# A change to a kernel

A Trainium2 kernel in Tile. Each change is traced through the code before it is run; then its result is given, and at the end why.

## The inputs

From the reference program:

~~~python
D_MODEL = 1024
BATCH = 1
SEQ = 1024
DEPTH = 2
CTX_LEN = 256
GRID_W = 64
N_MIXERS = 4
MLP_HIDDEN = 4 * D_MODEL
N_MOD = 6
NORM_EPS = 1e-6
NEG_INF = -1e30
ATTN_HEADS = 16
ATTN_KV_HEADS = 4
ATTN_GROUP = ATTN_HEADS // ATTN_KV_HEADS
HEAD_DIM = D_MODEL // ATTN_HEADS
WINDOW = 128
ATTN_BLOCK = 128
ROPE_BASE = 10000.0
ROPE_AXIS_DIM = HEAD_DIM // 2
ROPE_FREQS = ROPE_AXIS_DIM // 2
GLA_HEADS = 4
GLA_KEY_DIM = D_MODEL // 2
GLA_VAL_DIM = D_MODEL
GLA_DK = GLA_KEY_DIM // GLA_HEADS
GLA_DV = GLA_VAL_DIM // GLA_HEADS
GLA_GATE_RANK = 16
GLA_TAU = 16.0
SCAN_CHUNK = 64
RWKV_HEAD_SIZE = 64
RWKV_HEADS = D_MODEL // RWKV_HEAD_SIZE
RWKV_DECAY_RANK = 64
RWKV_AAA_RANK = 64
RWKV_GATE_RANK = 128
RWKV_LN_EPS = 64e-5
L2_EPS = 1e-12
HGRN_EXPAND = 128
HGRN_HEADS = D_MODEL // HGRN_EXPAND
HGRN_FORGET_DIM = HGRN_HEADS * HGRN_EXPAND
HGRN_IN_DIM = D_MODEL // HGRN_HEADS
N_ATTN_LAYERS = (DEPTH + 3) // N_MIXERS
N_GLA_LAYERS = (DEPTH + 2) // N_MIXERS
~~~

The reference program's inputs, by name, type and shape:

~~~text
x: float32 [1, 1024, 1024]
c: float32 [1, 1024]
ctx: float32 [1, 256, 1024]
c_ctx: float32 [1024]
w_mod: float32 [2, 1024, 6144]
b_mod: float32 [2, 6144]
g_pre_mix: float32 [2, 1024]
g_post_mix: float32 [2, 1024]
g_pre_mlp: float32 [2, 1024]
g_post_mlp: float32 [2, 1024]
w_mlp_in: float32 [2, 1024, 4096]
w_mlp_out: float32 [2, 4096, 1024]
attn_w_qkv: float32 [1, 1024, 1536]
attn_w_o: float32 [1, 1024, 1024]
attn_sink: float32 [1, 16]
gla_w_in: float32 [1, 1024, 3072]
gla_w_gate_down: float32 [1, 2, 1024, 16]
gla_w_gate_up: float32 [1, 2, 16, 512]
gla_gate_bias: float32 [1, 2, 512]
gla_g_norm: float32 [1, 256]
gla_w_o: float32 [1, 1024, 1024]
rwkv_mix: float32 [0, 6, 1024]
rwkv_w_rkv: float32 [0, 3, 1024, 1024]
rwkv_w0: float32 [0, 2, 1024]
rwkv_w_down: float32 [0, 2, 1024, 64]
rwkv_w_up: float32 [0, 2, 64, 1024]
rwkv_a0: float32 [0, 2, 1024]
rwkv_a_down: float32 [0, 2, 1024, 64]
rwkv_a_up: float32 [0, 2, 64, 1024]
rwkv_g_down: float32 [0, 1024, 128]
rwkv_g_up: float32 [0, 128, 1024]
rwkv_k_k: float32 [0, 1024]
rwkv_k_a: float32 [0, 1024]
rwkv_r_k: float32 [0, 16, 64]
rwkv_ln_w: float32 [0, 1024]
rwkv_ln_b: float32 [0, 1024]
rwkv_w_o: float32 [0, 1024, 1024]
hgrn_w_in: float32 [0, 1024, 3072]
hgrn_w_f: float32 [0, 2, 1024, 1024]
hgrn_lb: float32 [2, 1024]
hgrn_g_norm: float32 [0, 128]
hgrn_w_o: float32 [0, 1024, 1024]
~~~

## The kernel

This version passes the check below. Parts that the changes do not touch are left out, as marked.

~~~python
import heapq
import math
from contextlib import ExitStack
import numpy as np
import concourse.bass as bass
import concourse.tile as tile
from concourse import mybir
from concourse.masks import make_identity
F32 = mybir.dt.float32
F32R = mybir.dt.float32r
AF = mybir.ActivationFunctionType
ALU = mybir.AluOpType
PSUM = bass.MemoryType.PSUM
DRAM = bass.MemoryType.DRAM
P = 128
D = 1024
KT = D // P
SEQ = 1024
CTX = 256
NC_T = CTX // P
NL_T = SEQ // P
NT = NC_T + NL_T
HID = 4096
HEADS = 16
KVH = 4
HD = 64
GRID_W = 64
EPS = 1e-6
# ... lines 29 to 31 left out
DV = 256
# ... lines 33 to 39 left out
        self.kb, self.groups = kb, groups
        self.at = {i: (g, n) for g, grp in enumerate(groups) for n, i in enumerate(grp)}
        self.slots = [None] * len(groups)
# ... lines 43 to 50 left out
    def pieces(self, i):
        g, n = self.at[i]
        sl = self.alloc(g)
        per = KT // len(sl[0])
        ts = slice(P * n, P * (n + 1))
        return [(per * j, per * (j + 1), sl[0][j][:, :, ts], sl[1][j][:, :, ts]) for j in range(len(sl[0]))]
    def group(self, g, k):
        sl = self.slots[g]
        per = KT // len(sl[0])
        return tuple(sl[part][k // per][:, k % per, :] for part in range(2))
    def tile(self, i, k):
        g, n = self.at[i]
        return tuple(a[:, P * n : P * (n + 1)] for a in self.group(g, k))
# ... lines 64 to 66 left out
    def at(self, t, f):
        heapq.heappush(self.items, (max(t, self.now), self.n, f))
        self.n += 1
# ... lines 70 to 74 left out
class MlpIn:
    def __init__(self, kb, l, halves, ctx):
        self.kb, self.l, self.halves, self.ctx = kb, l, halves, ctx
        self.at = {i: (h, n) for h, tiles in enumerate(halves) for n, i in enumerate(tiles)}
        self.raw, self.ops = {}, {}
# ... lines 80 to 89 left out
        ts = slice(P * n, P * (n + 1))
        kb.modulated(xn, self.l, 1, kb.stream(i), put=lambda k: self.quarter(h, k // 4)[k % 4 // 2][:, k % 2, ts])
# ... lines 92 to 100 left out
        kb, raw = self.kb, self.raw
# ... lines 102 to 107 left out
    def apart(self, j, c):
        src = self.raw[{1: (0, 0), 2: (0, 1), 3: (0, 1), 4: (1, 1), 5: (0, 0), 6: "M", 7: (1, 0)}[j]][c]
        hi, lo = (self.kb.u((P, 2, 512), F32R, f"o{j}{p}") for p in "hl")
        self.kb.split(src, hi, lo)
        self.ops.setdefault(j, []).extend((hi[:, k, :], lo[:, k, :]) for k in range(2))
class Weights:
    def __init__(self, one):
        self.one, self.got = one, []
    def load(self, n=1):
        for _ in range(min(n, KT - len(self.got))):
            self.got.append(self.one(len(self.got)))
    def __getitem__(self, k):
        self.load(k + 1 - len(self.got))
        return self.got[k]
class Backbone:
# ... lines 123 to 128 stand in the diff
        self.hp = es.enter_context(tc.tile_pool(name="hp", bufs=6))
        self.pp = es.enter_context(tc.tile_pool(name="pp", bufs=1, space=PSUM))
        self.dp = es.enter_context(tc.tile_pool(name="dp", bufs=1, space=DRAM))
    def nm(self, s):
        self.n += 1
        return f"{s}_{self.n}"
    def u(self, shape=(P, 1024), dt=F32, s="u"):
        free = int(np.prod(shape[1:]))
        tl = self.up.tile([P, 1024], dt, tag="u", name=self.nm(s))
        if len(shape) == 4:
            return tl[:, :free].rearrange("p (a b c) -> p a b c", a=shape[1], b=shape[2])
        if len(shape) == 3:
            return tl[:, :free].rearrange("p (a b) -> p a b", a=shape[1])
        return tl[:, :free]
    def half(self, s="h", dt=F32):
        return self.hp.tile([P, 512], dt, tag="half", name=self.nm(s))
    def small(self, w, s="sm"):
        return self.sm.tile([P, w], F32, tag=f"s{w}", name=self.nm(s), bufs=12 if w == 2 else 6)
    def const(self, shape, s, dt=F32, tag=None):
# ... lines 148 to 153 stand in the diff
        self.nc.scalar.copy(hi, src)
        self.nc.vector.tensor_tensor(lo, src, hi.bitcast(F32), op=ALU.subtract)
    def weight(self, srcs, s="w"):
        raw = self.u(s=s + "r")
        for sl, ap in srcs:
            dst = raw[sl] if not callable(sl) else sl(raw)
            self.nc.sync.dma_start(dst, ap)
        hi, lo = self.u(dt=F32R, s=s + "h"), self.u(dt=F32R, s=s + "l")
        self.split(raw, hi, lo)
        return hi, lo
    def sums(self, c, out, a, b, op):
        (self.nc.gpsimd if c else self.nc.vector).tensor_tensor(out, a, b, op=op)
    def mm3(self, out, a, b, start, stop, onto=False):
        mm = self.nc.tensor.matmul
        mm(out, a[0], b[0], start=start, stop=False, skip_group_check=onto)
        mm(out, a[0], b[1], start=False, stop=False, skip_group_check=onto)
        mm(out, a[1], b[0], start=False, stop=stop, skip_group_check=onto)
    def rms(self, x, junk):
        ss = self.small(1, "ss")
        self.nc.scalar.activation(junk, x, AF.Square, accum_out=ss)
        return self.rstd(ss, 1, 1.0 / D)
# ... lines 175 to 191 left out
        rows = self.half("rows")[:40, :P]
# ... lines 193 to 217 left out
    def mod_sums(self, vectors):
        nc, t = self.nc, self.t
        units = [(l, j, k) for l, j in vectors for k in range(KT)]
        def load(n):
            l, j, k = units[n]
            raw = self.u(s="wm")
            nc.sync.dma_start(raw, t["w_mod"][l, P * k : P * (k + 1), D * j : D * (j + 1)])
            return raw
        raw = load(0)
        for n, (l, j, k) in enumerate(units):
            streams = range(2 if l == 0 or j < 2 else 1)
            if k == 0:
                acc = [self.u(s="ma") for _ in streams]
# ... lines 231 to 239 left out
            if k == KT - 1:
                self.mod_gate(l, j // 3, acc) if j % 3 == 2 else self.mod_columns(l, j, acc)
        yield
    def mod_columns(self, l, j, acc):
        nc = self.nc
        which = j // 3
        out = self.const([P, 2, KT], f"{'SG'[j % 3]}{l}{which}")
# ... lines 247 to 253 stand in the diff
                nc.vector.tensor_reduce(
                    out=col[:, 4 * q : 4 * (q + 1)], in_=pt.rearrange("p (c k) -> p c k", c=4), op=ALU.add,
                    axis=mybir.AxisListType.X,
                )
            nc.vector.tensor_tensor(col, col, self.bcol[:, l, KT * j : KT * (j + 1)], op=ALU.add)
            if j % 3 == 1:
                c0 = 16 * which + 8 * l
                nc.vector.scalar_tensor_tensor(col, col, 1.0, self.cols[:, c0 : c0 + KT], ALU.add, ALU.mult)
        self.pre.setdefault((l, which), [None, None])[1 - j % 3] = out
    def mod_gate(self, l, which, acc):
        nc, t = self.nc, self.t
# ... lines 265 to 271 stand in the diff
                cs = slice(512 * h, 512 * (h + 1))
                nc.sync.dma_start(bias[r : r + 32, :], t["b_mod"][l, c0 : c0 + D][cs].partition_broadcast(32))
                nc.sync.dma_start(gain[r : r + 32, :], t[key][l, cs].partition_broadcast(32))
                nc.tensor.matmul(
                    ps[r : r + 32, :], self.ones, acc[s % len(acc)][:, cs], start=True, stop=True, tile_position=(0, r)
                )
        gm = self.const([P, 512], f"gm{which}")
        nc.vector.tensor_tensor(gm, ps, bias, op=ALU.add)
        nc.vector.tensor_tensor(gm, gm, gain, op=ALU.mult)
        self.gm[l, which] = gm
    def mod_first(self):
        nc = self.nc
        G, S = (self.const([P, 2, KT], f"{n}00") for n in "GS")
# ... lines 285 to 288 left out
        def load(c):
            wm = [self.u((P, KT, P), s="wm") for _ in range(2)]
            for j in range(2):
                nc.sync.dma_start(wm[j], w[:, :, D * j + P * c : D * j + P * (c + 1)])
            return wm
        def step(c, wm):
            ps = self.ps1("mod")
# ... lines 296 to 305 left out
        def turn(c, m):
# ... lines 307 to 314 left out
            nc.vector.scalar_tensor_tensor(
                S[:, :, c], pc[:, 32:34], self.bcol[:, 0, c : c + 1], even[:, 0:2], ALU.add, ALU.add
            )
        return load, step, turn
    def gate_rows(self, l, which, s):
        nc = self.nc
        gm = self.gm[l, which]
# ... lines 322 to 328 stand in the diff
    def normed(self, x, junk=None):
        nc = self.nc
        xn = self.u(s="xn") if junk is None else x
        if junk is not None:
            x3 = x.rearrange("p (a b) -> p a b", a=junk.shape[1])
        r = self.rms(x, xn) if junk is None else self.rms(x3, junk)
        nc.vector.tensor_scalar(xn, x, r, None, ALU.mult)
        return xn
# ... lines 337 to 344 stand in the diff
            h = None if put else self.half("h").rearrange("p (k t) -> p k t", k=4)
            for k in range(4):
                kk = 4 * q + k
                to = put(kk) if put else h[:, k, :]
                src = pt[:, P * k : P * (k + 1)]
                sc, sh = G[:, s, kk : kk + 1], S[:, s, kk : kk + 1]
# ... lines 351 to 362 left out
        nc.vector.tensor_tensor(o, y, grow, op=ALU.mult)
# ... lines 364 to 368 left out
        src = t["ctx"][0, P * i : P * (i + 1), :] if i < NC_T else t["x"][0, P * (i - NC_T) : P * (i - NC_T + 1), :]
# ... lines 370 to 401 left out
        a, wq = h.tile(i, k), self.wq[k]
# ... lines 403 to 406 left out
    def first_tiles(self, xs, h, pre):
        nc = self.nc
        load, step, turn = self.mod_first()
        self.wq, self.wkv = [], []
        wm = [load(0)]
        xT = [self.u((P, 4, 2 * P), s="xT") for _ in range(2)]
        junk = h.alloc(0)[0][0]
        xn = [self.normed(xs.pop(0), junk) for _ in range(2)]
# ... lines 415 to 423 left out
        G, S = self.pre[0, 0]
# ... lines 425 to 469 left out
        st = {}
# ... lines 471 to 501 left out
        st = {}
        halves = (slice(0, 64), slice(64, 128))
# ... lines 504 to 522 left out
        def half(ap, i):
            v = ap.rearrange("p (g two f) -> p g two f", two=2, f=16)[:, :, i, :]
            return v.rearrange("p (h a) f -> p h a f", a=2)
# ... lines 526 to 530 left out
        x1, x2 = half(x, 0), half(x, 1)
        t3 = self.half("t3")[:, :w]
        nc.gpsimd.tensor_tensor(tmp(t3), x1, tab(1), op=ALU.mult)
        t1, t2 = self.half("t1")[:, :w], self.half("t2")[:, :w]
        nc.vector.tensor_tensor(tmp(t1), x1, tab(0), op=ALU.mult)
        nc.vector.tensor_tensor(tmp(t2), x2, tab(1), op=ALU.mult)
        nc.gpsimd.tensor_tensor(x2, x2, tab(0), op=ALU.mult)
        nc.vector.tensor_tensor(x1, tmp(t1), tmp(t2), op=ALU.subtract)
        nc.gpsimd.tensor_tensor(x2, x2, tmp(t3), op=ALU.add)
    def block(self, i):
        if i < NC_T:
            return 0, 0, CTX, self.mask[:, 384:640], list(range(NC_T))
        b = i - NC_T
        k0, k1 = max(b - 1, 0), min(b + 2, NL_T)
        nloc = P * (k1 - k0)
        if b == NL_T - 1:
            mask = self.mask.rearrange("p (a k) -> p a k", a=2)[:, :, 0:256]
        else:
            mask = self.mask[:, 384 - nloc : 640]
        return k0, k1, nloc + CTX, mask, [NC_T + k for k in range(k0, k1)] + list(range(NC_T))
    def scores(self, i, p, i4, qs):
        nc = self.nc
        k0, k1, w, mask, _ = self.block(i)
        off = 768 - w
        ps = [self.ps2("sc") for _ in range(2)]
# ... lines 556 to 568 left out
        nm, sums, den = self.small(2, "nm"), self.small(2, "sum"), self.small(2, "den")
        probs = []
        st = {"probs": probs, "nm": nm, "sums": sums, "den": den, "c0": c0}
# ... lines 572 to 582 left out
        nc.gpsimd.tensor_tensor(den, den, sums, op=ALU.add)
# ... lines 584 to 597 left out
        dst = self.u((P, 2, 512), s="pT")
        res = {}
        for c, part in enumerate(parts):
# ... lines 601 to 634 left out
        pairs = [(i, p, i4) for i in range(NT) for p in range(2) for i4 in range(4)]
# ... lines 636 to 672 left out
    def out_proj(self, o, wo, between):
        py = self.ps2("y")
        for k in range(KT):
            for n in range(2):
                sl = slice(512 * n, 512 * (n + 1))
                self.mm3(py[:, sl], (o[0][:, k, :], o[1][:, k, :]), (wo[k][0][:, sl], wo[k][1][:, sl]), k == 0, k == KT - 1)
            if k == KT // 2 - 1:
                between()
        return py
# ... lines 682 to 694 stand in the diff
        st = [{} for _ in range(n)]
        order = [(m, j) for j in (1, 2, 6, 7) for m in range(g)]
        for m in range(g):
            order += [(m, 5), (m, 4), (m, 3)] if m < g - 1 else [(m, 5), (g, 2), (m, 4), (g, 1), (m, 3)]
        for m in range(g, n):
            order += [(m, 6), (m, 5), (m, 7), (m + 1, 2), (m, 3), (m + 1, 1), (m, 4)]
        order = [(m, j) for m, j in order if m < n]
        if x.ctx:
# ... lines 703 to 709 left out
            order = full
        def load(m):
            s = st[m]
            s["r"] = [self.u((P, KT, P), s="wi") for _ in range(2)]
            for a, r in enumerate(s["r"]):
                c0 = P * (2 * m + a)
                nc.sync.dma_start(r, w_in[:, c0 : c0 + P].rearrange("(k p) n -> p k n", p=P))
            s["b"] = {11: s["r"][0][:, 0:4, :], 21: s["r"][0][:, 4:8, :], 12: s["r"][1][:, 0:4, :], 22: s["r"][1][:, 4:8, :]}
        def apart(m, j):
            s = st[m]
            src = s["M"] if j in (4, 6) else s["b"][{1: 11, 2: 21, 8: 12, 7: 12, 5: 11, 3: 22}[j]]
            op = self.u((P, 2, 4, P), F32R, f"wi{j}")
            self.split(src, op[:, 0], op[:, 1])
            s[j] = [(op[:, 0, k, :], op[:, 1, k, :]) for k in range(4)]
        def sums(m, j):
            s = st[m]
            b = s["b"]
            if j == 2:
                s["M"] = self.half("M").rearrange("p (k n) -> p k n", k=4)
            m2 = s.get("M")
            out, p, q, op = {
                3: (b[12], b[22], b[12], ALU.subtract),
                2: (m2, b[12], b[11], ALU.add),
                1: (b[11], b[22], m2, ALU.subtract),
                4: (m2, b[21], m2, ALU.subtract),
# ... lines 735 to 746 stand in the diff
                ph = self.half_bank("px")[:, :CTX]
                ops = s[1] + s[2] if j == "x0" else s[8] + s[3]
                for k in range(KT):
                    self.mm3(ph, ops[k], x.ctx.group(0, k), k == 0, k == KT - 1)
                s[j] = ph
                return
            bank = {5: "pc", 3: "pc", 2: "pb"}.get(j, "pa")
# ... lines 754 to 757 left out
            onto = j in (6, 7, 4, 3)
            for k in range(4):
                self.mm3(s[bank], s[j][k], x.ops[j][k], k == 0 and not onto, k == 3, onto)
        def after(m, j):
# ... lines 762 to 768 left out
            done = s.setdefault("done", set())
# ... lines 770 to 773 left out
            for need, part, bank, a, half in ((1, 2, "pb", 0, 0), (6, 3, "pc", 1, 0), (7, 5, "pc", 1, 1)):
                if j in (need, part) and {need, part} <= done:
                    t = s["s", need]
                    nc.vector.tensor_tensor(t, s[bank], t, op=ALU.add)
                    nc.scalar.activation(t, t, AF.Relu)
                    out(m, a, half, t)
            if j == 4:
                t = self.half("s4")
# ... lines 782 to 790 stand in the diff
            at[o] = t
            t += 2.56
        for m, j in order:
            tl.at(at[m, j], lambda m=m, j=j: step(m, j))
            tl.at(at[m, j] + 2.56, lambda m=m, j=j: after(m, j))
            if j in ("x0", "x1"):
                tl.at(at[m, j] + 7, lambda m=m, j=j: put_x(m, int(j[1])))
        lead = 5.2
        for m in range(n):
            when = {j: at[m, j] - lead for j in range(1, 8)}
# ... lines 801 to 813 left out
        for c in range(2):
            tl.at(at[0, 2] - 6, lambda c=c: x.apart(2, c))
            tl.at(at[0, 6] - 2, lambda c=c: x.apart(6, c))
            tl.at(at[0, 7] - 3, lambda c=c: x.apart(7, c))
            tl.at(at[0, 5] - 4, lambda c=c: x.apart(5, c))
            tl.at(at[0, 4] - 4, lambda c=c: x.apart(4, c))
            tl.at(at[0, 3] - 4, lambda c=c: x.apart(3, c))
# ... lines 821 to 1024 stand in the diff
        self.reset, self.zc = tail[:, :512].bitcast(F32), tail[:, 512:]
        nc.gpsimd.memset(self.reset, 1.0)
        nc.gpsimd.memset(self.reset.rearrange("p (c t) -> p c t", t=P)[:, :, 0:1], 0.0)
        ones = self.half("ones")[:, :P]
        nc.gpsimd.memset(ones, 1.0)
        tri = self.half("tri")[:, :P]
# ... lines 1031 to 1033 left out
        self.after = self.const([P, P], "after", mybir.dt.int32)
# ... lines 1035 to 1045 left out
    def gla_col_load(self, c0, q):
        raw = self.u((P, 2, 512), s="wgr")
        src = self.t["gla_w_in"][0][256 * q : 256 * (q + 1), c0 : c0 + 512]
        self.nc.sync.dma_start(raw, src.rearrange("(a p) n -> p a n", p=P))
        return raw
    def gla_col_apart(self, raw):
        hi, lo = (self.u((P, 2, 512), F32R, "wg" + x) for x in "hl")
        self.split(raw, hi, lo)
        return [(hi[:, a, :], lo[:, a, :]) for a in range(2)]
    def gla_head_weights(self, c0):
        src = self.t["gla_w_in"][0][:, c0 : c0 + P].rearrange("(k p) n -> p k n", p=P)
        hi, lo = self.weight([(lambda r: r.rearrange("p (k n) -> p k n", k=KT), src)], "wh")
# ... lines 1058 to 1063 left out
    def gla_v(self, h, i, w, hp):
        if (hp, i // 2) not in self.gv:
            self.gv[hp, i // 2] = self.u((P, 2, 512), s="gv")
        self.nc.scalar.copy(self.gv[hp, i // 2][:, i % 2, :], self.rows_proj(h, i, w))
    def gla_og(self, h, i, w, n):
        nc = self.nc
        og, px = self.half("og"), self.rows_proj(h, i, w)
        nc.scalar.activation(og, px, AF.Exp, scale=-1.0)
        nc.scalar.activation(og, og, AF.Ln, bias=1.0)
        nc.scalar.activation(og, og, AF.Exp, scale=-1.0)
        nc.vector.tensor_tensor(og, og, px, op=ALU.mult)
# ... lines 1075 to 1079 left out
        raw = self.u((P, KT, P), s="gd")
# ... lines 1081 to 1087 left out
        raw = self.u((P, 2, 512), s="gu")
# ... lines 1089 to 1216 left out
        pt = self.ps1("kT")
# ... lines 1218 to 1244 left out
        order = list(reversed(range(NC_T))) + list(reversed(range(NC_T, NT)))
# ... lines 1246 to 1304 left out
        on = self.u(s="on")
        ss = self.small(4, "ss4")
        for hd in range(GH):
# ... lines 1308 to 1311 left out
        for hd in range(GH):
# ... lines 1313 to 1317 left out
        hi, lo = self.u((P, KT, P), F32R, "oh"), self.u((P, KT, P), F32R, "ol")
# ... lines 1319 to 1326 left out
    def stream(self, i):
        return 1 if i < NC_T else 0
    def run(self):
# ... lines 1330 to 1332 left out
        groups = [[0, 1], [2, 3, 4, 5], [6, 7, 8, 9]]
# ... lines 1334 to 1375 left out
        rows = ready["rows"]
        later = self.const([P, 768], "later", tag="rope")
        self.gnorm, self.junk = later[:, :DV], later[:, DV:].bitcast(mybir.dt.bfloat16)
# ... lines 1379 to 1389 left out
            def onward(s):
                h.take(xn.pop(s), tiles[s])
                if tiles[s] == h.halves[0][-1]:
                    for c in range(2):
                        h.apart(1, c)
# ... lines 1395 to 1411 left out
        first = {}
        pairs = [(i, i + 4) for i in groups[1]]
        tl = Timeline()
        store = self.hidden_store(True)
        t1 = self.mlp_hidden(tl, 0, h1, store, 2)
# ... lines 1417 to 1423 left out
        more = self.mod_sums([(0, 5)] + [(1, j) for j in range(6)])
        def gla_first(s):
            first.setdefault("rows", {})[s] = self.gate_rows(0, 1, s)
        tl.at(1, rest[0])
        tl.at(10, rest[1])
        for n in range(56):
# ... lines 1430 to 1480 stand in the diff
            return self.gla_head_weights(P * 4 + P * head), self.gla_head_weights(P * head)
        def heads_ready(n, hp):
            if n == 4:
                ready["w"] = weights(2 * hp)
# ... lines 1485 to 1511 left out
        wv = self.gla_col_weights(1536)
# ... lines 1513 to 1519 left out
        on = {}
# ... lines 1521 to 1525 left out
        row = self.gate_rows(1, 0, 0)
        x3d = [self.dp.tile([P, D], F32, name=f"x3d{i}") for i in range(NL_T)]
        h3 = MlpIn(self, 1, groups[1:], None)
        tl = Timeline()
        store = self.hidden_store(False)
        t1 = self.mlp_hidden(tl, 0, h3, store, 3)
# ... lines 1532 to 1542 left out
        last, ends = {"x": {}}, {}
        tl.at(1, rest[0])
        tl.at(7, rest[1])
        def last_rows():
            last["row"] = self.gate_rows(1, 1, 0)
# ... lines 1548 to 1589 stand in the diff
        Backbone(es, tc, t, out).run()
def rope_tables():
    f = np.arange(16, dtype=np.float32)
    inv = np.float32(10000.0) ** (-f * np.float32(2.0) / np.float32(32.0))
    pos = np.arange(SEQ)
    row, col = (pos // GRID_W).astype(np.float32), (pos % GRID_W).astype(np.float32)
# ... lines 1596 to 1618 left out
~~~

## The check

Each version is built for the chip and then run in the instruction-level simulator with its race detector on. The run must end, and the outputs must be finite and agree with the reference within bounds. A version can fail by a data race, a semaphore race, a deadlock, NaN or inf, wrong values, a read of memory that it has not written, or a refusal by the build. The simulator fills memory that was never written with NaN and refuses most reads of bytes that still belong to an earlier tile. Tile gives a tile its slot at its first write; tiles of one tag take their slots in the order in which the code first writes them, while other ready work may be reordered; a deadlock over slots is found when the kernel is built. The race detector takes semaphore waits and drains, with what follows from them, as order. Queue order serves between TensorE's matmuls and transposes, except in the row-tile case below; on another engine it does not order a compute instruction's write after an earlier compute instruction's read, whatever the distance. It also counts as data races, when nothing orders them, two engines on one PSUM bank and 32-partition quadrant, reads included; two matmuls from different row tiles of one tiling mode into one bank and quadrant; and two Pool instructions in which different Q7 cores both read or both write the same 16 partitions, the cores being counted from each operand's start partition. A wait on an engine's compute instruction covers its earlier compute instructions. Most reads of SBUF or PSUM bytes last written under another tensor's name are refused, padding included.

## Change 1, to the kernel above

~~~diff
--- before.py
+++ after.py
@@ -123,6 +123,7 @@
     def __init__(self, es, tc, t, out):
         self.tc, self.nc, self.t, self.out = tc, tc.nc, t, out
         self.n = 0
+        self.tight = False
         self.cp = es.enter_context(tc.tile_pool(name="cp", bufs=1))
         self.sm = es.enter_context(tc.tile_pool(name="sm", bufs=4))
         self.up = es.enter_context(tc.tile_pool(name="up", bufs=SLOTS))
@@ -148,6 +149,8 @@
         return self.cp.tile(list(shape), dt, tag=tag or s, name=s)
     def ps2(self, s="s"):
         return self.pp.tile([P, 1024], F32, tag="s", name=self.nm(s), bufs=2)
+    def bank(self, s):
+        return self.half_bank(s) if self.tight else self.ps1(s)
     def ps1(self, s="b"):
         return self.pp.tile([P, 512], F32, tag="b", name=self.nm(s), bufs=4)
     def split(self, src, hi, lo):
@@ -247,7 +250,7 @@
         for s, a in enumerate(acc):
             col = out[:, s, :]
             for q in range(2):
-                pt = self.ps1("modT")
+                pt = self.bank("modT")
                 for c in range(4):
                     kk = 4 * q + c
                     nc.tensor.transpose(pt[:, P * c : P * (c + 1)], a[:, P * kk : P * (kk + 1)], self.ident)
@@ -265,7 +268,7 @@
         bias, gain = self.half("brow"), self.half("gp")
         c0 = D * (3 * which + 2)
         key = ("g_post_mix", "g_post_mlp")[which]
-        ps = self.ps1("mod")
+        ps = self.bank("mod")
         for s in range(2):
             for h in range(2):
                 r = 32 * (2 * s + h)
@@ -322,7 +325,7 @@
         row = self.u(s="grow")
         for j in range(2):
             r = 32 * (2 * s + j)
-            pb = self.ps1("grow")
+            pb = self.bank("grow")
             nc.tensor.matmul(pb, self.ident[:, r : r + 1].to_broadcast([P, P]), gm, start=True, stop=True)
             nc.scalar.copy(row[:, 512 * j : 512 * (j + 1)], pb)
         return row
@@ -337,8 +340,9 @@
     def modulated(self, xn, l, which, s, dst=(), put=None):
         nc = self.nc
         G, S = self.pre[l, which]
+        both = self.ps2("xt") if self.tight else None
         for q in range(2):
-            pt = self.ps1("xt")
+            pt = both[:, 512 * q : 512 * (q + 1)] if self.tight else self.ps1("xt")
             for k in range(4):
                 kk = 4 * q + k
                 nc.tensor.transpose(pt[:, P * k : P * (k + 1)], xn[:, P * kk : P * (kk + 1)], self.ident)
@@ -682,13 +686,13 @@
     def half_bank(self, s):
         return self.ps2(s)[:, :512]
     def hidden_store(self, ctx):
-        return [
-            (
-                self.dp.tile([P, 4, 2, P], F32, name=self.nm("hd")),
-                self.dp.tile([P, 2, P], F32, name=self.nm("hc")) if ctx else None,
-            )
-            for _ in range(HID // P)
-        ]
+        lat = [self.dp.tile([P, 2, 512], F32, name=self.nm("hd")) for _ in range(HID // P)]
+        if not ctx:
+            return lat, None
+        return lat, {
+            (r, a, kh): self.dp.tile([P, 8, P], F32, name=self.nm("hc"))
+            for r in range(2) for a in range(2) for kh in range(2)
+        }
     def mlp_hidden(self, tl, t0, x, store, g):
         nc, w_in = self.nc, self.t["w_mlp_in"][x.l]
         n = HID // P // 2
@@ -735,12 +739,12 @@
             }[j]
             nc.gpsimd.tensor_tensor(out, p, q, op=op)
         def squared(t, dst):
-            nc.gpsimd.tensor_tensor(dst, t, t, op=ALU.mult)
+            nc.scalar.activation(dst, t, AF.Square)
         def out(m, a, half, t):
             s = st[m]
             if ("h", a) not in s:
-                s["h", a] = self.u((P, 4, 2, P), s="h")
-            squared(t.rearrange("p (i t) -> p i t", i=4), s["h", a][:, :, half, :])
+                s["h", a] = self.u((P, 2, 512), s="h")
+            squared(t, s["h", a][:, half, :])
         def step(m, j):
             s = st[m]
             if j in ("x0", "x1"):
@@ -782,9 +786,10 @@
                 nc.scalar.activation(t, s["pa"], AF.Relu)
                 out(m, 0, 1, t)
         def put(m, a):
-            nc.sync.dma_start(store[2 * m + a][0], st[m]["h", a])
+            nc.sync.dma_start(store[0][2 * m + a], st[m]["h", a])
         def put_x(m, a):
-            nc.sync.dma_start(store[2 * m + a][1], st[m][f"x{a}"].rearrange("p (s t) -> p s t", s=2))
+            for r in range(2):
+                nc.sync.dma_start(store[1][r, a, m // 8][:, m % 8, :], st[m][f"x{a}"][:, P * r : P * (r + 1)])
         t = t0
         at = {}
         for o in order:
@@ -821,204 +826,160 @@
         tl.at(at[0, 6] + 0.5, lambda: x.last_sums(1))
         tl.at(at[0, 7], lambda: x.last_sums(4))
         return t
-    def mlp_out(self, tl, t0, l, pairs, sizes, store, finish, halved=False):
+    def mlp_out(self, tl, t0, l, pairs, store, split_last, done):
         nc, w_out = self.nc, self.t["w_mlp_out"][l]
+        lat_store, ctx_store = store
         ctx = [p for p, (i, _) in enumerate(pairs) if i < NC_T]
-        lat = [p for p in range(len(pairs)) if p not in ctx]
-        acc = {}
+        np_ = len(pairs)
+        mm = 0.68
+        step = mm * np_
+        order = (1, 6, 7, 4, 5, 3, 2)
+        when, t = {}, t0
+        for kh in range(2):
+            for k in order:
+                for j in range(8):
+                    when[kh, k, j] = t
+                    t += step
+        end = t
+        acc, banks, seen = {}, {}, set()
         quarter = {11: (0, 0), 12: (0, 1), 21: (1, 0), 22: (1, 1)}
-        seen = set()
-        def parcel(n, width, s):
-            per = 1024 // width
-            units = [self.u((P, per, width), s=s) for _ in range(-(-n // per))]
-            return [units[j // per][:, j % per, :] for j in range(n)]
-        def read(k, p, bank):
-            c = {1: 11, 6: 12, 7: 22, 4: 21, 5: 22, 3: 12, 2: 11}[k]
-            i = pairs[p][quarter[c][0]]
-            cs = slice(512 * quarter[c][1], 512 * (quarter[c][1] + 1))
+        k2, k3, raw, ops = {}, {}, {}, {}
+        c2, c3, craw, cops = {}, {}, {}, {}
+        def unit(s):
+            return self.u((P, 2, 512), s=s)
+        def hid(dst, m, q):
+            r, a = quarter[q]
+            nc.sync.dma_start(dst, lat_store[2 * m + a][:, r, :])
+        def wgt(dst, m, q):
+            a, c = quarter[q]
+            un = 2 * m + a
+            nc.sync.dma_start(dst, w_out[P * un : P * (un + 1), 512 * c : 512 * (c + 1)])
+        def fetch(kh, k, j):
+            m = 8 * kh + j
+            if k == 6:
+                k3[m], raw[k, m] = unit("k3"), unit("wh")
+                hid(k3[m][:, 0, :], m, 21)
+                wgt(k3[m][:, 1, :], m, 12)
+                hid(raw[k, m][:, 0, :], m, 22)
+                wgt(raw[k, m][:, 1, :], m, 22)
+                return
+            hq, wq = {1: (11, 11), 4: (22, 21), 5: (11, 22), 3: (12, 22), 2: (12, 21)}[k]
+            r = unit("k2" if k == 1 else "wh")
+            hid(r[:, 0, :], m, hq)
+            wgt(r[:, 1, :], m, wq)
+            if k == 1:
+                k2[m] = r
+            else:
+                raw[k, m] = r
+        def sums(kh, k, j):
+            m = 8 * kh + j
+            tt = nc.vector.tensor_tensor
+            if k == 6:
+                a, b, r = k2[m], k3[m], raw.pop((k, m))
+                tt(b[:, 0, :], a[:, 0, :], b[:, 0, :], op=ALU.subtract)
+                tt(b[:, 1, :], r[:, 1, :], b[:, 1, :], op=ALU.subtract)
+                tt(a[:, 0, :], r[:, 0, :], b[:, 0, :], op=ALU.subtract)
+                tt(a[:, 1, :], b[:, 1, :], a[:, 1, :], op=ALU.add)
+                return
+            a, r = k2[m], raw[k, m]
+            if k in (4, 5):
+                tt(r[:, 1, :], r[:, 1, :], a[:, 1, :], op=ALU.subtract)
+            if k == 5:
+                tt(r[:, 0, :], a[:, 0, :], r[:, 0, :], op=ALU.add)
+            if k == 3:
+                tt(r[:, 0, :], r[:, 0, :], a[:, 0, :], op=ALU.subtract)
+        def apart(kh, k, j):
+            m = 8 * kh + j
+            src = k2[m] if k in (1, 6) else k3[m] if k == 7 else raw[k, m]
+            hi, lo = (self.u((P, 2, 512), F32R, "o" + x) for x in "hl")
+            self.split(src, hi, lo)
+            ops[k, m] = hi, lo
+        def cload(dst, kh, q):
+            nc.sync.dma_start(dst, ctx_store[(*quarter[q], kh)])
+        def cfetch(kh, k):
+            def one(q):
+                x = self.u((P, 8, P), s="cx")
+                cload(x, kh, q)
+                return x
+            if k == 1:
+                c2[kh] = one(11)
+            elif k == 6:
+                c3[kh], craw[kh, k] = one(21), one(22)
+            elif k != 7:
+                craw[kh, k] = one({4: 22, 5: 11, 3: 12, 2: 12}[k])
+        def csums(kh, k):
+            tt = nc.vector.tensor_tensor
+            if k == 6:
+                tt(c3[kh], c2[kh], c3[kh], op=ALU.subtract)
+                tt(c2[kh], craw[kh, k], c3[kh], op=ALU.subtract)
+            elif k == 5:
+                tt(craw[kh, k], c2[kh], craw[kh, k], op=ALU.add)
+            elif k == 3:
+                tt(craw[kh, k], craw[kh, k], c2[kh], op=ALU.subtract)
+        def capart(kh, k):
+            src = c2[kh] if k in (1, 6) else c3[kh] if k == 7 else craw[kh, k]
+            hi, lo = (self.u((P, 8, P), F32R, "c" + x) for x in "hl")
+            self.split(src, hi, lo)
+            cops[kh, k] = hi, lo
+        def product(kh, k, j, p):
+            m = 8 * kh + j
+            chain = 0 if k in (1, 6, 7, 4) else 1 if k in (5, 3) else 2
+            if j == 0 and k in (1, 5, 2):
+                banks[p, chain] = self.half_bank("px") if p in ctx else self.ps1("p")
+            hi, lo = ops[k, m]
+            if p in ctx:
+                a = [x[:, j, :] for x in cops[kh, k]]
+            else:
+                q = p - len(ctx)
+                a = [x[:, 0, P * q : P * (q + 1)] for x in (hi, lo)]
+            onto = k in (6, 7, 4, 3)
+            self.mm3(banks[p, chain], a, (hi[:, 1, :], lo[:, 1, :]), j == 0 and not onto, j == 7, onto)
+        def read(kh, k, p):
+            chain = 0 if k in (1, 6, 7, 4) else 1 if k in (5, 3) else 2
+            r, c = quarter[{1: 11, 6: 12, 7: 22, 4: 21, 5: 22, 3: 12, 2: 11}[k]]
+            i = pairs[p][r]
+            cs = slice(512 * c, 512 * (c + 1))
             if i not in acc:
                 acc[i] = self.u(s="acc")
-            if (c, p) in seen:
-                nc.vector.tensor_add(acc[i][:, cs], acc[i][:, cs], bank)
+            if (i, c) in seen:
+                nc.vector.tensor_add(acc[i][:, cs], acc[i][:, cs], banks[p, chain])
             else:
-                seen.add((c, p))
-                nc.scalar.copy(acc[i][:, cs], bank)
-        class Block:
-            pass
-        def weights(b):
-            nu = len(b.F)
-            b.wop, b.w = {}, {}
-            def load(which):
-                for j, un in enumerate(b.F if which == 0 else b.S):
-                    r = self.u(s="wu")
-                    nc.sync.dma_start(r, w_out[P * un : P * (un + 1), :])
-                    for c in range(2):
-                        b.w[which, c, j] = r[:, 512 * c : 512 * (c + 1)]
-            def sums(k, j):
-                if k == 2 and (2, 0) not in b.w:
-                    for n, m in enumerate(parcel(nu, 512, "wM")):
-                        b.w[2, n] = m
-                w, m = b.w, b.w.get((2, j))
-                out, x, y, op = {
-                    3: (w[0, 1, j], w[1, 1, j], w[0, 1, j], ALU.subtract),
-                    2: (m, w[0, 1, j], w[0, 0, j], ALU.add),
-                    1: (w[0, 0, j], w[1, 1, j], m, ALU.subtract),
-                    4: (m, w[1, 0, j], m, ALU.subtract),
-                }[k]
-                nc.gpsimd.tensor_tensor(out, x, y, op=op)
-            def apart(k, j):
-                src = b.w[{1: (0, 0, j), 2: (1, 0, j), 3: (1, 1, j), 4: (2, j), 5: (0, 0, j), 6: (2, j), 7: (0, 1, j)}[k]]
-                op = self.u((P, 2, 512), F32R, f"wu{k}")
-                self.split(src, op[:, 0], op[:, 1])
-                b.wop.setdefault(k, []).append((op[:, 0], op[:, 1]))
-            return load, sums, apart
-        def hidden(b):
-            nu = len(b.F)
-            b.hop, b.h = {}, {}
-            def load(which):
-                units = b.F if which == 0 else b.S
-                for j, un in enumerate(units):
-                    r = self.u((P, 4, 2, P), s="hr")
-                    nc.sync.dma_start(r, store[un][0])
-                    for a in range(2):
-                        b.h[a, which, j] = r[:, :, a, :]
+                seen.add((i, c))
+                nc.scalar.copy(acc[i][:, cs], banks[p, chain])
+            if kh == 1:
+                what = {5: "whole", 3: "half", 2: "whole"}.get(k)
+                if what:
+                    done(what, i, acc[i] if what == "half" else acc.pop(i))
+        for kh in range(2):
+            for n, k in enumerate(order):
+                for j in range(8):
+                    late = kh == 1 and k == 2 and j >= 8 - split_last
+                    t = when[kh, k, j]
+                    if late:
+                        n0 = 8 - split_last
+                        t = when[kh, k, n0] - 0.65 * (split_last - 1) + 1.35 * (j - n0)
+                    ts = t - 4.5
+                    if k == 6:
+                        ts = when[kh, 1, 0] + (1.35 * j + 0.6) * step
+                    if k != 7:
+                        tl.at((t if k == 1 else ts) - 9, lambda kh=kh, k=k, j=j: fetch(kh, k, j))
+                    if k not in (1, 7, 2):
+                        tl.at(ts, lambda kh=kh, k=k, j=j: sums(kh, k, j))
+                    tl.at(t - 3.6, lambda kh=kh, k=k, j=j: apart(kh, k, j))
+                    for p in range(np_):
+                        tp = t + mm * p
+                        if late:
+                            tp = when[kh, k, 8 - split_last] + mm * (split_last * p + j - 8 + split_last)
+                        tl.at(tp, lambda kh=kh, k=k, j=j, p=p: product(kh, k, j, p))
+                        if j == 7:
+                            tl.at(tp + mm + 0.2, lambda kh=kh, k=k, p=p: read(kh, k, p))
                 if ctx:
-                    r = self.u((P, nu, 2 * P), s="hx")
-                    for j, un in enumerate(units):
-                        nc.sync.dma_start(r[:, j, :], store[un][1].rearrange("p s t -> p (s t)"))
-                    r = r.rearrange("p j (s t) -> p j s t", s=2)
-                    for a in range(2):
-                        b.h[a, which, nu] = r[:, :, a, :]
-            def sums(k, j):
-                if k == 2 and (2, 0) not in b.h:
-                    for n, m in enumerate(parcel(nu, 512, "hM")):
-                        b.h[2, n] = m.rearrange("p (i t) -> p i t", i=4)
-                    if ctx:
-                        b.h[2, nu] = self.half("hM")[:, : P * nu].rearrange("p (j t) -> p j t", j=nu)
-                h, m = b.h, b.h.get((2, j))
-                out, x, y, op = {
-                    3: (h[1, 0, j], h[0, 0, j], h[1, 0, j], ALU.subtract),
-                    2: (m, h[1, 1, j], h[1, 0, j], ALU.subtract),
-                    1: (h[0, 0, j], m, h[0, 0, j], ALU.add),
-                    4: (m, h[0, 1, j], m, ALU.subtract),
-                }[k]
-                nc.gpsimd.tensor_tensor(out, x, y, op=op)
-            def apart(k, j):
-                src = b.h[
-                    {1: (0, 0, j), 2: (0, 1, j), 3: (2, j), 4: (1, 1, j), 5: (0, 0, j), 6: (2, j), 7: (1, 0, j)}[k]
-                ]
-                n = 4 if j < nu else nu
-                op = self.u((P, 2, n, P), F32R, f"h{k}")
-                self.split(src, op[:, 0], op[:, 1])
-                b.hop.setdefault(k, []).append(op)
-            return load, sums, apart
-        def products(b, k, bank, ops):
-            onto = k in (6, 7, 4, 3)
-            for j in range(len(b.F)):
-                self.mm3(bank, ops(k, j), b.wop[k][j], j == 0 and not onto, j == len(b.F) - 1, onto)
-        def spread(t0, t1, fs):
-            for n, f in enumerate(fs):
-                tl.at(t0 + (t1 - t0) * n / len(fs), f)
-        dur = 0.64
-        def block(b, t):
-            nu = len(b.F)
-            order = (1, 6, 7, 4, 5, 3, 2)
-            d = dur * nu * len(pairs)
-            when = {k: t + d * n for n, k in enumerate(order)}
-            w, h = weights(b), hidden(b)
-            for which in range(2):
-                tl.at(t - 2.3 * d + 0.3 * d * which, lambda which=which: (w[0](which), h[0](which)))
-            def of(n, w_keys, h_keys):
-                fs = [(w[n], k, j) for k in w_keys for j in range(nu)]
-                fs += [(h[n], k, j) for k in h_keys for j in range(nu + bool(ctx))]
-                fs.sort(key=lambda f: ((w_keys + h_keys).index(f[1]), f[2]))
-                return [lambda f=f: f[0](f[1], f[2]) for f in fs]
-            e = 1.5
-            spread(when[1] - 1.5 * d - e, when[1] - 0.1 * d - e, of(1, [3, 2], [3, 2]))
-            for k in order:
-                spread(when[k] - d - e, when[k] - e, of(2, [k], [k]))
-            spread(when[6] - e, when[7] - e, of(1, [1, 4], []))
-            spread(when[7] - e, when[4] - e, of(1, [], [1]))
-            spread(when[4] - e, when[5] - e, of(1, [], [4]))
-            banks = {}
-            def part(k, p):
-                if k in (1, 5, 2):
-                    banks[p, k == 1] = self.half_bank("px") if p in ctx else self.ps1("p")
-                if p in ctx:
-                    ops = lambda k, j: [b.hop[k][nu][:, c, j, :] for c in range(2)]
-                else:
-                    ops = lambda k, j: [b.hop[k][j][:, c, p - len(ctx), :] for c in range(2)]
-                products(b, k, banks[p, k in (1, 6, 7, 4)], ops)
-            for k in order:
-                for n, p in enumerate(ctx + lat):
-                    tp = when[k] + dur * nu * n
-                    tl.at(tp, lambda k=k, p=p: part(k, p))
-                    tl.at(tp + dur * nu + 0.3, lambda k=k, p=p: read(k, p, banks[p, k in (1, 6, 7, 4)]))
-            return t + 7 * d
-        def last_block(units, t):
-            tiles = sorted(i for pair in pairs for i in pair)
-            d = dur * len(units) * 2
-            raw, w, h, x = {}, {}, {}, {}
-            def load_w(n):
-                raw[n] = self.u(s="wu")
-                nc.sync.dma_start(raw[n], w_out[P * units[n] : P * (units[n] + 1), :])
-            def load_h(n):
-                raw["h", n] = self.u((P, 4, 2, P), s="hr")
-                nc.sync.dma_start(raw["h", n], store[units[n]][0])
-            def load_x():
-                raw["x"] = self.u((P, len(units), 2 * P), s="hx")
-                for n, un in enumerate(units):
-                    nc.sync.dma_start(raw["x"][:, n, :], store[un][1].rearrange("p s t -> p (s t)"))
-            def apart(src, shape, to, n):
-                to[n] = [self.u(shape, F32R, s="la") for _ in range(2)]
-                self.split(src, *to[n])
-            def tile_products(i, halved):
-                lhsT = []
-                for n in range(len(units)):
-                    if i < NC_T:
-                        lhsT.append([part[:, n, P * i : P * (i + 1)] for part in x[0]])
-                    else:
-                        half, j = divmod(i - NC_T, 4)
-                        lhsT.append([part[:, j, half, :] for part in h[n]])
-                odd = i % 2 == 1 and not ctx
-                py = None if odd else self.ps2("py")
-                banks = [self.ps1("py") for _ in range(2)] if odd else [py[:, 512 * c : 512 * (c + 1)] for c in range(2)]
-                for c, bank in enumerate(banks):
-                    cs = slice(512 * c, 512 * (c + 1))
-                    for n in range(len(units)):
-                        self.mm3(bank, lhsT[n], [part[:, cs] for part in w[n]], n == 0, n == len(units) - 1)
-                    if halved:
-                        nc.vector.tensor_add(acc[i][:, cs], acc[i][:, cs], bank)
-                        finish(i, acc[i], c)
-                return banks if odd else [py]
-            def end(i, py):
-                w = D // len(py)
-                for c, bank in enumerate(py):
-                    nc.vector.tensor_add(acc[i][:, w * c : w * (c + 1)], acc[i][:, w * c : w * (c + 1)], bank)
-                finish(i, acc.pop(i))
-            for n in range(len(units)):
-                tl.at(t - 24 + n, lambda n=n: load_w(n))
-                tl.at(t - 24 + n, lambda n=n: load_h(n))
-                tl.at(t - 10 + 2 * n, lambda n=n: apart(raw.pop(n), (P, 1024), w, n))
-                tl.at(t - 10 + 2 * n, lambda n=n: apart(raw.pop(("h", n)), (P, 4, 2, P), h, n))
-            if ctx:
-                tl.at(t - 24, load_x)
-                tl.at(t - 10, lambda: apart(raw.pop("x"), (P, len(units), 2 * P), x, 0))
-            py = {}
-            for n, i in enumerate(tiles):
-                if halved and i == tiles[-1]:
-                    tl.at(t + d * n, lambda i=i: tile_products(i, True))
-                else:
-                    tl.at(t + d * n, lambda i=i: py.update({i: tile_products(i, False)}))
-                    tl.at(t + d * (n + 1), lambda i=i: end(i, py.pop(i)))
-            return t + d * len(tiles)
-        t, u0 = t0, 0
-        for nu in sizes:
-            b = Block()
-            b.F, b.S = range(u0, u0 + nu), range(u0 + nu, u0 + 2 * nu)
-            u0 += 2 * nu
-            t = block(b, t)
-        return t, last_block(range(u0, HID // P), t)
+                    t = when[kh, k, 0]
+                    tl.at(t - 14, lambda kh=kh, k=k: cfetch(kh, k))
+                    if k in (6, 5, 3):
+                        tl.at(t - 7, lambda kh=kh, k=k: csums(kh, k))
+                    tl.at(t - 4.6, lambda kh=kh, k=k: capart(kh, k))
+        return {k: when[1, k, 0] for k in order}, when[1, 2, 8 - split_last], end
     def gla_consts(self):
         nc, t = self.nc, self.t
         tail = self.const([P, 768], "tail", F32R, tag="mask")
@@ -1430,51 +1391,63 @@
             tl.at(30 + n * (t1 - 60) / 56, lambda: next(more))
         x2d = [self.dp.tile([P, D], F32, name=f"x2d{i}") for i in range(NL_T)]
         h2 = Acts(self, groups)
-        x1, xn = {}, {}
+        self.gla_consts()
+        first["wv"], raws, x1, xn, rs = [], [], {}, {}, {}
         def load_x1(i):
             x1[i] = self.u(s="x1")
             nc.sync.dma_start(x1[i], x1d[i])
-        rs = {}
-        def finish0(i, y):
-            if i < NT:
-                if i == 0:
-                    load_x1(0)
-                if i + 1 < NT:
-                    load_x1(i + 1)
-                rs[i] = self.rms(y, self.junk)
-            if 1 <= i <= NT:
-                x2 = xn[i - 1]
-                nc.vector.scalar_tensor_tensor(x2, x2, rs.pop(i - 1), x1.pop(i - 1), ALU.mult, ALU.add)
-                if i - 1 >= NC_T:
-                    nc.sync.dma_start(x2d[i - 1 - NC_T], x2)
-            if 3 <= i <= NT + 2:
-                self.modulated(xn.pop(i - 3), 1, 0, self.stream(i - 3), h2.pieces(i - 3))
-            if i < NT:
-                nc.gpsimd.tensor_tensor(y, y, first["rows"][self.stream(i)], op=ALU.mult)
-                xn[i] = y
-            if 1 <= i <= NT:
-                to = self.u(s="xn")
-                rs[i - 1] = self.rms(x2, to)
-                xn[i - 1] = x2, to
-            if 2 <= i <= NT + 1:
-                x2, to = xn[i - 2]
-                nc.vector.tensor_scalar(to, x2, rs.pop(i - 2), None, ALU.mult)
-                xn[i - 2] = to
-            if i >= 4:
-                self.gla_v(h2, i - 4, first["wv"], 0)
-        self.gla_consts()
-        t2, t3 = self.mlp_out(tl, t1, 0, [(0, 1)] + pairs, (3, 3, 3, 3, 3), store, finish0)
-        first["wv"] = []
-        raws = []
+        def residual0(i, y):
+            rs[i] = self.rms(y, self.junk)
+            nc.vector.tensor_tensor(y, y, first["rows"][self.stream(i)], op=ALU.mult)
+            xn[i] = y
+        def residual1(i):
+            x2 = xn[i]
+            nc.vector.scalar_tensor_tensor(x2, x2, rs.pop(i), x1.pop(i), ALU.mult, ALU.add)
+            if i >= NC_T:
+                nc.sync.dma_start(x2d[i - NC_T], x2)
+            to = self.u(s="xn")
+            rs[i] = self.rms(x2, to)
+            xn[i] = x2, to
+        def residual2(i):
+            x2, to = xn[i]
+            nc.vector.tensor_scalar(to, x2, rs.pop(i), None, ALU.mult)
+            xn[i] = to
+        def onward(i):
+            self.modulated(xn.pop(i), 1, 0, self.stream(i), h2.pieces(i))
+        spots = {}
+        def finish0(what, i, y):
+            if what == "half":
+                return
+            t = spots[i]
+            tl.at(t, lambda: residual0(i, y))
+            tl.at(t + 2.5, lambda: residual1(i))
+            tl.at(t + 5, lambda: residual2(i))
+            tl.at(t + 7, lambda: onward(i))
+        def tighten(on):
+            self.tight = on
+        tl.at(t1 - 1, lambda: tighten(True))
+        ts, tp, te = self.mlp_out(tl, t1, 0, [(0, 1)] + pairs, store, 4, finish0)
+        early, late = [1] + groups[2], [0] + groups[1]
+        gap = (tp - ts[3] - 22) / 5
+        for n, i in enumerate(early):
+            spots[i] = ts[3] + 5 + gap * n
+        for n, i in enumerate(late):
+            spots[i] = tp + 0.68 * 4 * (n + 1) + 1 + 2.8 * n
+        for i in early + late:
+            tl.at(spots[i] - 6, lambda i=i: load_x1(i))
         for n in range(4):
-            tl.at(t2 - 26 + n, lambda n=n: raws.append(self.gla_col_load(1024, n)))
-            tl.at(t2 - 14 + 3 * n, lambda: first["wv"].extend(self.gla_col_apart(raws.pop(0))))
+            tl.at(te - 26 + n, lambda n=n: raws.append(self.gla_col_load(1024, n)))
+            tl.at(te - 14 + 3 * n, lambda: first["wv"].extend(self.gla_col_apart(raws.pop(0))))
         for s in range(2):
-            tl.at(t2 - 26 + 6 * s, lambda s=s: gla_first(s))
-        tl.at(t2 - 12, lambda: next(more))
+            tl.at(ts[5] - 10 + 4 * s, lambda s=s: gla_first(s))
+        tl.at(t1 + 60, lambda: next(more))
+        at = te
+        for i in early + late:
+            at = max(at, spots[i] + 12)
+            tl.at(at, lambda i=i: self.gla_v(h2, i, first["wv"], 0))
+            at += 5.45
         tl.run()
-        for i in range(NT, NT + 4):
-            finish0(i, None)
+        self.tight = False
         lat = range(NC_T, NT)
         ready = {}
         def weights(head):
@@ -1548,42 +1521,49 @@
         def load_x3(i):
             x = last["x"][i] = self.u(s="x3")
             nc.sync.dma_start(x, x3d[i - NC_T])
-        def finish1(i, y, n=None):
-            x, row = last["x"][i], last["row"]
-            if n is None:
+        def scaled(i, o, r, halves):
+            for k in range(halves):
+                sl = slice(D // halves * k, D // halves * (k + 1))
+                nc.vector.scalar_tensor_tensor(o[:, sl], o[:, sl], r, last["x"][i][:, sl], ALU.mult, ALU.add)
+                nc.sync.dma_start(self.out[0, P * (i - NC_T) : P * (i - NC_T + 1), sl], o[:, sl])
+        def finish1(what, i, y):
+            row = last["row"]
+            if i in groups[2]:
                 r = self.rms(y, self.junk)
                 o = self.u(s="xo")
                 nc.vector.tensor_tensor(o, y, row, op=ALU.mult)
-                ends[i] = o, r
-                if i > NC_T:
-                    output(i - 1)
+                scaled(i, o, r, 1)
                 return
-            sl = slice(512 * n, 512 * (n + 1))
-            if n == 0:
+            c = 1 if what == "half" else 0
+            sl = slice(512 * c, 512 * (c + 1))
+            if c:
                 ends[i] = self.u(s="xo"), self.small(2, "ss")
             o, ss = ends[i]
-            nc.scalar.activation(self.junk[:, sl], y[:, sl], AF.Square, accum_out=ss[:, n : n + 1])
-            if n == 0:
-                nc.gpsimd.tensor_scalar(ss[:, 0:1], ss[:, 0:1], 1.0 / D, EPS, ALU.mult, ALU.add)
-                nc.vector.tensor_tensor(o[:, sl], y[:, sl], row[:, sl], op=ALU.mult)
-                output(i - 1)
+            nc.scalar.activation(self.junk[:, sl], y[:, sl], AF.Square, accum_out=ss[:, c : c + 1])
+            nc.vector.tensor_tensor(o[:, sl], y[:, sl], row[:, sl], op=ALU.mult)
+            if c:
+                nc.gpsimd.tensor_scalar(ss[:, 1:2], ss[:, 1:2], 1.0 / D, EPS, ALU.mult, ALU.add)
                 return
             r = self.small(1, "rs")
-            nc.gpsimd.tensor_scalar(r, ss[:, 1:2], 1.0 / D, ss[:, 0:1], ALU.mult, ALU.add)
+            nc.gpsimd.tensor_scalar(r, ss[:, 0:1], 1.0 / D, ss[:, 1:2], ALU.mult, ALU.add)
             nc.gpsimd.tensor_tensor(r, r, self.mhalf[:, :1], op=ALU.pow)
-            nc.vector.tensor_tensor(o[:, sl], y[:, sl], row[:, sl], op=ALU.mult)
-            for k in range(2):
-                sl = slice(512 * k, 512 * (k + 1))
-                nc.vector.scalar_tensor_tensor(o[:, sl], o[:, sl], r, x[:, sl], ALU.mult, ALU.add)
-                nc.sync.dma_start(self.out[0, P * (i - NC_T) : P * (i - NC_T + 1), sl], o[:, sl])
-        def output(i):
-            o, r = ends.pop(i)
-            nc.vector.scalar_tensor_tensor(o, o, r, last["x"][i], ALU.mult, ALU.add)
-            nc.sync.dma_start(self.out[0, P * (i - NC_T) : P * (i - NC_T + 1), :], o)
-        t2, t3 = self.mlp_out(tl, t1, 1, pairs, (4, 4, 3, 3), store, finish1, True)
-        tl.at(t2 - 10, last_rows)
-        for n, i in enumerate(lat):
-            tl.at(t2 + (t3 - t2) * n / 8 - 8, lambda i=i: load_x3(i))
+            scaled(i, o, r, 2)
+        spots = {}
+        def spaced(what, i, y):
+            t = spots.get((what, i))
+            if t is None:
+                finish1(what, i, y)
+            else:
+                tl.at(t, lambda: finish1(what, i, y))
+        self.tight = True
+        ts, tp, te = self.mlp_out(tl, t1, 1, pairs, store, 5, spaced)
+        for n, i in enumerate(groups[2]):
+            spots["whole", i] = ts[3] + 3 + 5.5 * n
+            tl.at(ts[3] - 5 + 5.5 * n, lambda i=i: load_x3(i))
+        for n, i in enumerate(groups[1]):
+            spots["half", i] = ts[2] + 2 + 2.7 * n
+            tl.at(ts[2] + 4 + 2.7 * n, lambda i=i: load_x3(i))
+        tl.at(ts[5] - 10, last_rows)
         tl.run()
 def backbone(tc, t, out):
     with ExitStack() as es:
~~~

### Trace

1. Hunks in order.
   - `__init__`: adds the flag `self.tight`.
   - `bank(s)`: new; tag "s" (2 bufs of 2 banks) when tight, else tag "b" (4 bufs of 1 bank).
   - `mod_columns`, `mod_gate`, `gate_rows`: PSUM tile now comes from `bank`.
   - `modulated`: one ps2 tile `both` when tight.
   - `hidden_store`: latent units [P,2,512]; context tiles keyed (r,a,kh), [P,8,P].
   - `squared`/`out`/`put`/`put_x`: Square on ScalarE, new layouts.
   - `mlp_out`: rewritten, seven products over two halves of eight units, chains held in PSUM.
   - `run`, layer 0: new timeline, `gla_first` at `ts[5] - 10`, the last `next(more)` at `t1 + 60`.
   - `run`, layer 1: `finish1`, `spaced`, `scaled`, new load times.

2. Is the product algebra right? k=6 makes k3 = (A11-A21, B22-B12) and k2 = (A22-A11+A21, B11+B22-B12). k=4 gives A22·(B21-T2). k=5 gives (S2+A11)·(B22-T2) = (A21+A22)(B12-B11). k=3 gives (A12-S2)·B22, and k=2 gives A12·B21. Reads: P1 to 11, +P6 to 12, +P7 to 22, +P4 to 21, P5 to 22, P5+P3 to 12, P2 to 11. These are the right four sums.

3. Does the in-place update of k2 come before its split for k=1? `apart(0,1,j)` is at t1+3.4j-3.6; `sums(0,6,j)` is at t1+(1.35j+0.6)·3.4. j=0: -3.6 against +2.04. j=4: 10.0 against 20.4. j=7: 20.2 against 34.2. `apart(0,6,7)` is at t1+47.4, after its sums. Order holds.

4. Store layout: `out` fills `s["h", a][:, half, :]`, with column 128q inside for tile q; `hid` reads `lat_store[2*m+a][:, r, :]` and `product` takes columns `P*q` with q = p-1 in layer 0. Pairs (2,6)...(5,9) match. Context: `put_x` writes slot m%8 of (r,a,m//8), and `cload` reads eight units. Each slot is written once before the read. Closed.

5. Chains in PSUM: k=1 j=0 starts, k=6,7,4 go on with start=False. The Trainium skill's PSUM page says a matmul without the first flag adds where the bit is set, and a synchronised read mid-group is permitted. Each pair has its own bank, so no start clears another chain.

6. Tag "b": four latent pairs hold four slots. `product(.,5,0,p)` comes at when5+0.68p; `read(.,4,p)` is at when5-3.4+0.68p+0.88, earlier. p=1: -1.84 against +0.68. p=4: +0.20 against +2.72. No circular wait on "b" from this.

7. Tag "s": the context pair holds one of two slots for a whole chain. In kh=1 its chain 0 opens at when[1,1,0] and is read last after product (1,4,7,0). Every `bank` user shares the other slot. Does anything keep that slot for long?

8. The generator `more` covers (0,5) and six vectors of layer 1: 7·8 = 56 units. The run calls it 56 times before t1 and once more. The bare `yield` at its end is the last stop; line numbers 231 to 239 are left out, but 57 calls for 56 units plus the final `yield` fit one yield per unit in those lines, ahead of `if k == KT - 1: self.mod_gate(...)`. So the 57th call does `mod_gate(1, 1, acc)`, now at t1+60.

9. `mod_gate` allocates `gm = self.const([P, 512], f"gm{which}")`, so `gm1` has one slot in `cp` (bufs=1). (0,5) had taken `gm1` for `self.gm[0, 1]`. Its readers are `gate_rows(0, 1, s)` through `gla_first`. Formerly these ran at t2-26 and t2-20, and the 57th call at t2-12. Now the readers are at `ts[5] - 10 + 4*s`. With step 3.4, ts[5] = t1 + (56+32)·3.4 = t1+299.2, so the readers stand at t1+289 and t1+293, after the new `gm1`.

10. Could the readers simply be scheduled ahead of the blocked write? The write `nc.vector.tensor_tensor(gm, ps, bias, op=ALU.add)` waits for the old `gm1` to be released, which needs both `gate_rows(0,1,s)`. Other ready work may move ahead, so what those calls need has to be followed.

11. At t1+60 `tight` is True (set at t1-1), so `ps = self.bank("mod")` is a tag-"s" tile. Its four matmuls write it; its reader is the blocked `gm` write. One of the two "s" slots is therefore held until `gate_rows(0,1,1)` is done. The px chains go on through the remaining one: kh=0 chains 1 and 2, then kh=1 chain 0.

12. At t1+289 `gate_rows` asks `pb = self.bank("grow")`, again tag "s". One slot is held by `mod`, the other by px chain 0 of kh=1. That px is released only by `read(1,4,0)`, after `product(1,4,7,0)`, which needs `ops[4, 15]` from `apart(1,4,7)`.

13. Can `apart(1,4,7)` run first? It is at when[1,4,7]-3.6 = t1+299.2-3.4-3.6 = t1+292.2, later in the code than `row = self.u(s="grow")` at t1+289.2. Both are tag "u", and tiles of one tag are first written in code order. `row` is first written by `nc.scalar.copy(row[:, 0:512], pb)`, which needs `pb`. The hi/lo tiles of `apart(1,4,7)` must wait for `row`.

14. The cycle closes: row waits for pb; pb for an "s" slot; px for product (4,7); that for tiles behind row in tag "u"; the other "s" slot for `gm[1,1]`; that for `gm[0,1]`'s release; that for pb. Free space in `up` does not help, since order is what binds.

15. Remaining places. `modulated` under tight writes both halves of `both` and reads each; 1024 fp32 cover two banks, and each transpose stays in one. VectorE sums use two SBUF inputs at partition 0. ScalarE Square into SBUF is legal. Layer 1 halves: k=3 calls done "half" for column half 1, k=2 "whole" for 0; `finish1` combines ss[:,1] and ss[:,0] consistently. Nothing earlier fails there.

16. Weighing: the arithmetic and layouts close; the slot cycle over `gm1`, the two "s" slots and the order of tag "u" stands on every schedule. The one inference is that the 57th call performs the last `mod_gate`, supported by the call count. The forecast is a deadlock found at the build.

Verdict before the run: it deadlocks (chance of passing: 6 in 100).

### Result

The version deadlocked.

~~~text
DeadlockException: Deadlock detected!
Tile gm1_11319 (needed by I-11320, InstTensorTensor from kernel.py::282) is waiting for a slot of tag 'gm1' (without tag= or offset=, a tile's tag is its name) of pool 'cp' (bufs=1); all of that tag's slots are held by gm1_7984.
Tile grow_2338_12989 (needed by I-12990, InstMatmult from kernel.py::329) is waiting for a slot of tag 's' of pool 'pp' (bufs=2); all of that tag's slots are held by mod_2089_11306, px_2237_12271.
If the tiles on a line above must be live at the same time, raise bufs= for their tag or give some of them another tag.
  line 1595, in kernel: with tile.TileContext(nc, schedule_with_timeline_sim=True) as tc:
~~~

## Trying a fix

Steps 9 to 14 found it: gm1_11319 waits on gm1_7984, while mod_2089_11306 and px_2237_12271 hold tag 's' against grow_2338_12989. The line at `t1 + 60` set it off. The repair can place the last `next(more)` after both `gla_first` calls, without another constant tile.

~~~diff
--- before.py
+++ after.py
@@ -1441,5 +1441,5 @@
         for s in range(2):
             tl.at(ts[5] - 10 + 4 * s, lambda s=s: gla_first(s))
-        tl.at(t1 + 60, lambda: next(more))
+        tl.at(ts[5] - 3, lambda: next(more))
         at = te
         for i in early + late:
~~~

Both `gate_rows(0, 1, s)` calls stand at `ts[5] - 10` and `ts[5] - 6`, so the old `gm1` has all its readers ahead of the new write at `ts[5] - 3`, and the `mod` bank can drain. One `ma` tile of tag "u" now stays live about 236 time units longer; `SLOTS` is not printed, so room there is likely, not certain. A fault in the rewritten finish or in layer 1 may still be hidden. Chance of passing: 64 in 100.

The patched version passed the check.

The pass confirms that the later step removes the cycle at the build, and that the longer-lived `ma` tile fits. It does not show how much room was left, and the patched version was not run on a chip. The patch cures the fault and gives up the early slot of the last `mod_gate`. Moving both `gla_first` calls ahead of `t1 + 60` would give the same order of reads and write; that was not run.

## Why change 1 failed

The deciding rule is one slot per tag in a `bufs=1` pool whose tiles give no `bufs=` of their own, with first writes in code order; it comes from the `cp` pool's line, `const`, and the check's statement. Before the change both `gla_first` calls, at t2-26 and t2-20, stood ahead of the last `next(more)` at t2-12, so the old `gm1` had its readers placed before the new one was written. After it, the waiting write of the new `gm1` also keeps `mod` in one of the two slots of tag "s". The matmul that reads the old `gm1` needs such a slot for `grow`, and `px` holds the other.

On a chip. The build stops while the instructions are being ordered, so no program exists and nothing reaches a chip.

The trace in hindsight. Steps 9 to 14 decided it, and their times hold on recount. Step 8 rested on left-out lines when it gave the last `mod_gate` to the 57th call; the message, with a second `gm1` and its `mod` tile, and the pass after that call alone was moved bear this out. The tag "u" link of step 13 is not named by the message and stays likely, from the code. The patched version places that call at t1+296.2, after the readers at t1+289.2 and t1+293.2.

To carry over. When calls are rescheduled and PSUM tiles move to a shared tag, check each `bufs=1` name that is written twice: place all readers of the old tile before the new write, or the input of that write can hold a slot that those readers need.
